# A change to a kernel

A Trainium2 kernel in Tile for eight cores. Each change is traced through the code before it is run; then its result is given, and at the end why.

## The inputs

From the reference program:

~~~python
D_MODEL = 1024
BATCH = 1
SEQ = 1024
DEPTH = 1
CHUNK = 64
D_MIX = D_MODEL
SB_HEADS = 8
SB_HEAD_DIM = 64
D_SB = SB_HEADS * SB_HEAD_DIM
CONV_GROUPS = 8
D_CONV = D_MIX - D_SB
CONV_WIDTH = 3
Q_BLOCK = 128
D_IN_PROJ = 3 * D_SB + 3 * D_CONV
PEER_HEADS = 8
N_KEYS = 128
N_EXPERTS = N_KEYS * N_KEYS
D_KEY = 256
D_HALF = D_KEY // 2
TOPK_HALF = 16
TOPK = 16
TOKEN_BLOCK = 128
EPS = 1e-6
kernel_name = "hymba_stickbreak_shortconv_peer_block"
_drawn_inputs = setup_float32
def setup_float32(seed: int = 0) -> dict:
    key = jax.random.key(0)
    ks = jax.random.split(key, 16)
    f32 = jnp.float32
    def gain(k, n):
        return (1.0 + 0.02 * jax.random.normal(k, (DEPTH, n))).astype(f32)
    return {
        "x": jax.random.normal(ks[0], (BATCH, SEQ, D_MODEL), f32),
        "norm1_g": gain(ks[1], D_MODEL),
        "w_in": jax.random.normal(ks[2], (DEPTH, D_MODEL, D_IN_PROJ), f32) * D_MODEL ** -0.5,
        "q_norm_g": gain(ks[3], SB_HEAD_DIM),
        "k_norm_g": gain(ks[4], SB_HEAD_DIM),
        "conv_w": jax.random.normal(ks[5], (DEPTH, CONV_WIDTH, D_CONV), f32) * CONV_WIDTH ** -0.5,
        "sb_out_g": gain(ks[6], D_SB),
        "conv_out_g": gain(ks[7], D_CONV),
        "w_out": jax.random.normal(ks[8], (DEPTH, D_MIX, D_MODEL), f32) * D_MIX ** -0.5,
        "norm2_g": gain(ks[9], D_MODEL),
        "peer_w_q": jax.random.normal(ks[10], (DEPTH, D_MODEL, PEER_HEADS * D_KEY), f32) * D_MODEL ** -0.5,
        "peer_sub_keys": jax.random.normal(ks[11], (DEPTH, 2, N_KEYS, D_HALF), f32) * D_HALF ** -0.5,
        "peer_u": jax.random.normal(ks[12], (DEPTH, N_EXPERTS, D_MODEL), f32) * D_MODEL ** -0.5,
        "peer_v": jax.random.normal(ks[13], (DEPTH, N_EXPERTS, D_MODEL), f32) * 0.5,
    }
def setup_float32(seed=0):
    import zlib
    import numpy as np
    out = dict(_drawn_inputs(seed))
    spreads = {}
    factors = {'q_norm_g': 11.161,
     'k_norm_g': 15.521,
     'conv_out_g': 2.81,
     'sb_out_g': 5.178,
     'norm2_g': 3.55}
    for name, (base, spread) in spreads.items():
        noise = np.random.default_rng([zlib.crc32(name.encode()), seed]).standard_normal(out[name].shape)
        drawn = base * np.exp(spread * noise) if base else spread * noise
        out[name] = __import__('jax').numpy.asarray(drawn.astype(out[name].dtype))
    for name, factor in factors.items():
        out[name] = (out[name] * factor).astype(out[name].dtype)
    return out
def setup_inputs():
    return {k: jnp.asarray(v).astype(jnp.bfloat16) for k, v in setup_float32(0).items()}
~~~

## The kernel

This version passes the check below.

~~~python
from concourse import mybir, bass
AF = mybir.ActivationFunctionType
OP = mybir.AluOpType
AX = mybir.AxisListType
BF = mybir.dt.bfloat16
F16 = mybir.dt.float16
F32 = mybir.dt.float32
I32 = mybir.dt.int32
GROUPS = [list(range(8))]
EPS = 1e-6
KB = 1024
NH = 2
TH = 512
TO = 64
BIG = 1.0e30
def input_shard_spec():
    cores = ("core_a", "core_b", "hbm")
    return {"peer_u": (None, cores, None), "peer_v": (None, cores, None)}
def kernel(tc, ins, outs):
    nc = tc.nc
    pid = nc.sync.partition_id()
    pida = nc.scalar.partition_id()
    x = ins["x"][0]
    out = outs[0][0]
    E = mybir.EngineType
    big_cm = tc.sbuf_pool(name="big", bufs=1)
    nrm_cm = tc.sbuf_pool(name="nrm", bufs=1)
    ps_cm = tc.psum_pool(name="ps", bufs=8)
    with big_cm as big, nrm_cm as nrm, ps_cm as psp:
        def bt(shape, dt, off, name):
            return big.tile(shape, dt, name=name, offset=off)
        turn = {}
        def rt(shape, dt, offs, name):
            turn[name] = turn.get(name, -1) + 1
            return bt(shape, dt, offs[turn[name] % len(offs)], name)
        def ps(shape=(128, 512), dt=F32, name="b", tag="b"):
            return psp.tile(list(shape), dt, name=name, tag=tag, bufs=3 if tag == "u" else 5)
        def bcast(dst, src, **kw):
            with tc.collective(replica_groups=GROUPS, shared_outs=[dst], sems=1) as cc:
                (r,) = cc.sems
                inc = cc.remote_dma_broadcast_einops(dst, src, remote_sem=r, **kw)
                cc.wait_inc(r, inc, acquire=[dst])
        g1t = nrm.tile([8, 128], BF, name="g1t")
        nc.scalar.dma_start(out=g1t[:], in_=ins["norm1_g"][0].rearrange("(a p) -> a p", p=128))
        xT = bt([128, 8, 1024], BF, 112 * KB, "xT")
        wraw = bt([128, 6, 8, 64], BF, 144 * KB, "wraw")
        wi = ins["w_in"][0].rearrange("(a p) (g c) -> p a g c", p=128, g=6)
        def load_x(n, d):
            nc.sync.dma_start_transpose(out=xT[:, d:d + 2, n * 512:(n + 1) * 512], in_=x[n * 512:(n + 1) * 512, d * 128:(d + 2) * 128])
        for i in range(6):
            nc.scalar.dma_start(out=wraw[:, i], in_=wi[:, :, i, bass.ds(pida * 64, 64)])
            if i < 4:
                load_x(0, 2 * i)
        pidp = nc.gpsimd.partition_id()
        gt = nrm.tile([31, 128], BF, name="gt")
        nc.vector.memset(gt[:], 0.0)
        nc.gpsimd.dma_start(out=gt[16:17, 0:64], in_=ins["q_norm_g"][:, :])
        nc.gpsimd.dma_start(out=gt[17:18, 0:64], in_=ins["k_norm_g"][:, :])
        nc.gpsimd.dma_start(out=gt[28:31, 0:64], in_=ins["conv_w"][0][:, bass.ds(pidp * 64, 64)])
        nc.gpsimd.dma_start(out=gt[0:8, :], in_=ins["norm2_g"][0].rearrange("(a p) -> a p", p=128))
        nc.gpsimd.dma_start(out=gt[8:16, 0:64], in_=ins["sb_out_g"][0].rearrange("(a p) -> a p", p=64))
        nc.gpsimd.dma_start(out=gt[8:16, 64:128], in_=ins["conv_out_g"][0].rearrange("(a p) -> a p", p=64))
        for d in range(0, 8, 2):
            load_x(1, d)
        UT = [bt([128, 8, 1024], BF, 16 * KB * e, f"UT{e}") for e in range(2)]
        def load_u(e, d):
            nc.sync.dma_start_transpose(out=UT[e][:, d:d + 2, :],
                                        in_=ins["peer_u"][0][e * 1024:(e + 1) * 1024, d * 128:(d + 2) * 128])
        wout = bt([128, 8, 1024], BF, 32 * KB, "wout")
        for d in range(0, 8, 2):
            load_u(0, d)
        kT = nrm.tile([128, 2, 128], BF, name="keysT")
        for j in range(2):
            nc.sync.dma_start_transpose(out=kT[:, j, :], in_=ins["peer_sub_keys"][0, j])
        for r in range(0, 8, 4):
            for half in range(2):
                nc.sync.dma_start(out=wout[half * 64:half * 64 + 64, r:r + 4],
                                  in_=ins["w_out"][0][half * 512 + r * 64:half * 512 + (r + 4) * 64, :].rearrange("(r p) d -> p r d", p=64))
        xoT = []
        for h in range(NH):
            t = bt([128, 8, TO], BF, (144 + h) * KB, f"xoT{h}")
            nc.sync.dma_start(out=t[:], in_=xT[:, :, bass.ds(pid * TO + h * TH, TO)])
            xoT.append(t)
        wq = nrm.tile([128, 8, 256], BF, name="wq")
        ones = nrm.tile([128, 128], BF, name="ones")
        nc.vector.memset(ones[:], 1.0)
        blk = nrm.tile([128, 128], BF, name="blk")
        nc.vector.memset(blk[:], 0.0)
        nc.vector.memset(blk[0:64, 0:64], 1.0)
        nc.vector.memset(blk[64:128, 64:128], 1.0)
        idb = nrm.tile([128, 128], BF, name="idb")
        nc.gpsimd.affine_select(out=idb[:], in_=ones[:], pattern=[[1, 128]], base=0,
                                channel_multiplier=-1, compare_op=OP.is_equal, fill=0.0)
        tri = nrm.tile([128, 128], BF, name="tri")
        nc.gpsimd.affine_select(out=tri[:], in_=ones[:], pattern=[[-1, 128]], base=0,
                                channel_multiplier=1, compare_op=OP.is_gt, fill=0.0)
        hid = nrm.tile([128, 128], BF, name="hid")
        nc.gpsimd.tensor_tensor(hid[:], tri[:], idb[:], op=OP.add)
        nc.gpsimd.tensor_scalar(hid[:], hid[:], -BIG, None, op0=OP.mult)
        idf = nrm.tile([128, 128], F32, name="idf")
        nc.gpsimd.tensor_copy(idf[:], idb[:])
        iot = nrm.tile([128, 128], I32, name="iot")
        nc.gpsimd.iota(iot[:], pattern=[[1, 128]], base=0, channel_multiplier=0)
        iotc = nrm.tile([128, 50], I32, name="iotc")
        segs = []
        off = 0
        for a in range(8):
            nb = 16 // (a + 1)
            segs.append((a, off, nb))
            nc.gpsimd.iota(iotc[:, off:off + nb], pattern=[[1, nb]], base=a * 16, channel_multiplier=0)
            off += nb
        nc.gpsimd.iota(iotc[:, off:off + 8], pattern=[[16, 8]], base=8 * 16, channel_multiplier=0)
        tail_off = off
        iotm = nrm.tile([128, 128, 16], BF, name="iotm")
        nc.gpsimd.tensor_copy(iotm[:], iot[:].unsqueeze(2).to_broadcast([128, 128, 16]))
        sel = nrm.tile([128, 4, 128], BF, name="sel")
        nc.gpsimd.memset(sel[:], 0.0)
        def fill_sel():
            nc.vector.tensor_reduce(out=sel[:, 0, 0:16], in_=idb[:].rearrange("p (r i) -> p i r", i=16), axis=AX.X, op=OP.max)
            for m in range(1, 4):
                nc.vector.tensor_copy(sel[:, m, 32 * m:32 * m + 16], sel[:, 0, 0:16])
        epsc = nrm.tile([128, 1], F32, name="epsc")
        nc.vector.memset(epsc[:], EPS)
        pre = nrm.tile([128, 1], F32, name="pre")
        nc.scalar.activation(pre[:], epsc[:], AF.Sqrt)
        warm = ps(name="warm", tag="u")
        N2 = [slice(0, 512), slice(512, 1024)]
        pj = [[ps(name=f"pj{g}{n}", tag="b" if n == 0 else "u") for n in range(2)] for g in range(3)]
        pcs = ps([128, 2, 4, 4], F32, name="pc")
        pc = [pcs[:, 0], pcs[:, 1]]
        wg = [bt([128, 8, 128], F16, (64 + 2 * g) * KB, f"wg{g}") for g in range(3)]
        sq = [bt([128, 1024], BF, (80 + 2 * d) * KB, f"sq{d}") for d in range(8)]
        g1c = nrm.tile([128, 8], F32, name="g1c")
        gc = nrm.tile([128, 31], F32, name="gc")
        gqk = nrm.tile([128, 1], F32, name="gqk")
        def project_one(n, d, g):
            nc.tensor.matmul(pj[g][n][:], wg[g][:, d, :], xT[:, d, N2[n]], start=(d == 0), stop=(d == 7))
        def project(n, d):
            for g in range(3):
                project_one(n, d, g)
        def column_squares(n):
            ds = (1, 3, 5, 6, 7) if n == 0 else range(8)
            for j in range(4):
                for d in ds:
                    c = n * 512 + j * 128
                    nc.tensor.matmul(pc[n][:, j, 0:1], sq[d][:, c:c + 128], ones[:, 0:1], start=(d == ds[0]), stop=(d == 7))
        def square_x(n, d, eng=None):
            (eng or nc.vector).tensor_tensor(sq[d][:, N2[n]], xT[:, d, N2[n]], xT[:, d, N2[n]], op=OP.mult)
        def load_phase():
            for _ in range(6):
                nc.tensor.matmul(warm[:], ones[:], ones[:, 0:1].to_broadcast([128, 512]), start=True, stop=True)
            g1p = ps([128, 8], BF, "g1p", "b")
            nc.tensor.transpose(g1p[:], g1t[:], idb[0:8, 0:8])
            nc.vector.tensor_copy(g1c[:], g1p[:])
            for i in range(6):
                nc.vector.tensor_tensor(wg[i // 2][:, :, (i % 2) * 64:(i % 2) * 64 + 64], wraw[:, i],
                                        g1c[:].unsqueeze(2).to_broadcast([128, 8, 64]), op=OP.mult)
                if 1 <= i <= 3:
                    for d in (2 * i - 2, 2 * i - 1):
                        square_x(0, d)
                    nc.vector.tensor_tensor(sq[d][:, 0:512], sq[d][:, 0:512], sq[d - 1][:, 0:512], op=OP.add)
            for d in range(8):
                project_one(0, d, 0)
            for d in (6, 7):
                nc.scalar.activation(sq[d][:, N2[0]], xT[:, d, N2[0]], AF.Square)
        def gains():
            gp = ps([128, 31], BF, "gp")
            nc.tensor.transpose(gp[:], gt[:], idb[0:31, 0:31])
            nc.vector.tensor_copy(gc[:], gp[:])
            nc.vector.scalar_tensor_tensor(gqk[0:64], gc[0:64, 16:17], 8.0, gc[0:64, 17:18], op0=OP.mult, op1=OP.mult)
            nc.gpsimd.tensor_copy(gob[:], gc[:, 8:16].unsqueeze(2).to_broadcast([128, 8, TO]))
        def rsqrt(dst, xin, tmp):
            nc.vector.tensor_scalar(dst.bitcast(I32), xin.bitcast(I32), -0.5, float(0x5f3759df), op0=OP.mult, op1=OP.add)
            for _ in range(2):
                nc.vector.scalar_tensor_tensor(tmp, dst, -0.5, xin, op0=OP.mult, op1=OP.mult)
                nc.vector.tensor_tensor(tmp, tmp, dst, op=OP.mult)
                nc.vector.scalar_tensor_tensor(dst, tmp, 1.5, dst, op0=OP.add, op1=OP.mult)
        H = slice(64, 128)
        L = slice(0, 64)
        f = []
        for n in range(2):
            o4 = 48 * KB + 8 * KB * n
            f.append(dict(
                sqk=bt([128, 512], BF, (182 + n) * KB, f"sqk{n}"),
                rr=nrm.tile([128, 3, 4], F32, name=f"rr{n}"),
                rk=nrm.tile([128, 4], F32, name=f"rk{n}"),
                wide=bt([128, 4, 2, 64], F32, o4, f"wide{n}"),
                qf=bt([64, 512], F32, o4 + 2 * KB, f"qf{n}"),
                iv=bt([64, 512], F32, o4 + 4 * KB, f"iv{n}"),
                iv2=bt([64, 512], F32, o4 + 6 * KB, f"ivq{n}"),
                q=bt([64, 512], F16, (176 + n) * KB, f"qT{n}"),
                k=bt([64, 512], F16, (178 + n) * KB, f"kN{n}"),
                vx=bt([128, 512], BF, (180 + n) * KB, f"vx{n}"),
                bc=bt([128, 512], BF, (150 + n) * KB, f"bc{n}"),
                v=bt([128, 4, 64], BF, 72 * KB + 512 * n, f"vs{n}"),
                u0=bt([128, 512], F32, 160 * KB + 8 * KB * n, f"u0{n}"),
                u=bt([128, 514], F32, 162 * KB + 8 * KB * n, f"uu{n}"),
                y=bt([128, 512], F32, 164 * KB + 8 * KB * n + 512, f"y{n}"),
                mixed=bt([128, TH], BF, (73 + n) * KB, f"mixed{n}")))
        mixed = [f[n]["mixed"] for n in range(2)]
        def squares(n):
            t = f[n]
            nc.scalar.activation(t["sqk"][:], pj[0][n][:], AF.Square)
        def pc_squares(n):
            t = f[n]
            for j in range(4):
                nc.tensor.matmul(pc[n][:, j, 1:3], t["sqk"][:, j * 128:(j + 1) * 128], blk[:, 0:128:64], start=True, stop=True)
        def evac_k(n):
            if n == 0:
                nc.vector.tensor_copy(f[n]["k"][:], pj[0][n][H])
            else:
                nc.scalar.copy(f[n]["k"][:], pj[0][n][H])
        def evac_x(n):
            nc.scalar.copy(f[n]["vx"][:], pj[1][n][:])
        def evac_b(n):
            nc.scalar.copy(f[n]["bc"][:], pj[2][n][:])
            nc.scalar.activation(f[n]["iv2"][:], f[n]["iv"][:], AF.Square)
            nc.gpsimd.tensor_tensor(f[n]["u0"][L], f[n]["vx"][H], f[n]["bc"][H], op=OP.mult)
        def evac_q(n):
            nc.scalar.activation(f[n]["qf"][:], pj[0][n][L], AF.Identity, scale=gqk[L])
        def norms(n):
            t = f[n]
            rr = t["rr"]
            rx = rr if n == 0 else nrm.tile([128, 3, 4], F32, name="rx")
            nc.vector.tensor_scalar(rx[:, 0], pc[n][:, :, 0], 1.0 / 1024, EPS, op0=OP.mult, op1=OP.add)
            for i in (1, 2):
                nc.vector.scalar_tensor_tensor(rx[:, i], rx[:, 0], 64 * EPS, pc[n][:, :, i], op0=OP.mult, op1=OP.add)
            if n == 0:
                nc.scalar.activation(rr[:], rr[:], AF.Sqrt)
                nc.vector.reciprocal(rr[:], rr[:])
                nc.scalar.activation(pre[:], epsc[:], AF.Softplus)
            else:
                rs = nrm.tile([128, 3, 4], F32, name="rs")
                rsqrt(rr[:], rx[:], rs[:])
        def spread(n):
            t = f[n]
            rr = t["rr"]
            nc.vector.tensor_copy(t["wide"][:], rr[:, 0:2].rearrange("p i j -> p j i").unsqueeze(3).to_broadcast([128, 4, 2, 64]))
            nc.vector.tensor_scalar(t["rk"][:], rr[:, 2], -1.0, None, op0=OP.mult)
        def row_spread(n):
            t = f[n]
            wide = t["wide"]
            row = ps(name="row")
            for j in range(4):
                nc.tensor.matmul(row[:, j * 128:(j + 1) * 128], wide[:, j].rearrange("p i c -> p (i c)"), idf[:], start=True, stop=True)
            t["row"] = row
        def scaled_q(n):
            t = f[n]
            nc.vector.tensor_tensor(t["q"][:], t["qf"][:], t["row"][H], op=OP.mult)
        def scaled_iv(n):
            t = f[n]
            nc.scalar.copy(t["iv"][:], t["row"][L])
        def evac_v(n):
            t = f[n]
            vp = ps([128, 4, 64], BF, "vp")
            for j in range(4):
                nc.tensor.transpose(vp[:, j, :], t["vx"][L, j * 128:(j + 1) * 128], idb[0:64, 0:64])
            nc.vector.tensor_tensor(t["v"][:], vp[:], t["rr"][:, 0].unsqueeze(2).to_broadcast([128, 4, 64]), op=OP.mult)
        def conv_a(n):
            t = f[n]
            u = t["u"]
            nc.gpsimd.tensor_tensor(u[L, 2:514], t["u0"][L], t["iv2"][:], op=OP.mult)
            if n == 0:
                nc.gpsimd.memset(u[L, 0:2], 0.0)
            else:
                nc.gpsimd.tensor_copy(u[L, 0:2], f[0]["u"][L, 512:514])
            nc.gpsimd.tensor_scalar(t["y"][L], u[L, 2:514], gc[L, 30:31], None, op0=OP.mult)
            nc.gpsimd.tensor_tensor(t["u0"][L], t["bc"][L], t["iv"][:], op=OP.mult)
        def conv_tap(n, w):
            t = f[n]
            u, y = t["u"], t["y"]
            nc.vector.scalar_tensor_tensor(y[L], u[L, w:512 + w], gc[L, 28 + w:29 + w], y[L], op0=OP.mult, op1=OP.add)
        def conv_out(n):
            t = f[n]
            nc.vector.tensor_tensor(t["mixed"][H, :], t["y"][L], t["u0"][L], op=OP.mult)
        l2 = [bt([128, 512], F32, (96 + 2 * j) * KB, f"l2{j}") for j in range(8)]
        at = [dict(S=None, z={}, cols={}, a={}, o=None) for _ in range(2)]
        def att_z(q, j):
            A = at[q]
            c0 = max(0, 128 * j - 512 * q)
            N = 512 - c0
            A["cols"][j] = (c0, N)
            diag = j >= 4 * q
            z = ps(name="z")
            nc.tensor.matmul(z[:, :N], f[j // 4]["k"][:, (j % 4) * 128:(j % 4) * 128 + 128], f[q]["q"][:, c0:512],
                             start=True, stop=not diag)
            if diag:
                nc.tensor.matmul(z[:, 0:128], idb[:], hid[:], start=False, stop=True)
            A["z"][j] = z
        def att_step(q, j):
            A = at[q]
            c0, N = A["cols"][j]
            z, S = A["z"][j], A["S"]
            sp = rt([128, 512], F16, [128 * KB, 129 * KB, 75 * KB, 76 * KB], "sp")
            nc.scalar.activation(sp[:, c0:512], z[:, :N], AF.Softplus, scale=f[j // 4]["rr"][:, 2, j % 4:j % 4 + 1])
            nc.scalar.activation(l2[j][:, :N], z[:, :N], AF.Softplus, scale=f[j // 4]["rk"][:, j % 4:j % 4 + 1])
            C = ps(name="C")
            nc.tensor.matmul(C[:, :N], tri[:], sp[:, c0:512], start=True, stop=(S is None))
            if S is not None:
                c0p = A["c0p"]
                nc.tensor.matmul(C[:, c0p - c0:N], ones[:], S[:, c0p:512], start=False, stop=True)
            if j > 0:
                S2 = rt([128, 512], BF, [131 * KB, 132 * KB, 133 * KB], "S")
                if S is None:
                    nc.vector.tensor_copy(S2[:, c0:512], sp[:, c0:512])
                else:
                    if c0p > c0:
                        nc.vector.tensor_copy(S2[:, c0:c0p], sp[:, c0:c0p])
                    nc.vector.tensor_tensor(S2[:, c0p:512], sp[:, c0p:512], S[:, c0p:512], op=OP.add)
                A["S"] = S2
                A["c0p"] = c0
            nc.vector.tensor_tensor(l2[j][:, :N], l2[j][:, :N], C[:, :N], op=OP.add)
        def att_exp(q, j):
            A = at[q]
            c0, N = A["cols"][j]
            a = rt([128, 512], BF, [134 * KB, 135 * KB, 130 * KB, 77 * KB], "a")
            nc.scalar.activation(a[:, c0:512], l2[j][:, :N], AF.Exp, scale=-1.0)
            A["a"][j] = a
        def att_o(q, j):
            A = at[q]
            c0, N = A["cols"][j]
            if A["o"] is None:
                A["o"] = ps(name="o")
            nc.tensor.matmul(A["o"][0:64, c0:512], f[j // 4]["v"][:, j % 4, :], A["a"][j][:, c0:512], start=(j == 0), stop=(j == 4 * q + 3))
        def attend(q):
            nc.vector.tensor_copy(mixed[q][0:64, :], at[q]["o"][0:64, :])
        gob = nrm.tile([128, 8, TO], BF, name="gob")
        h2T = [bt([128, 8, 8, TO], BF, (64 + 8 * h) * KB, f"h2T{h}") for h in range(NH)]
        x1n = [bt([128, 1024], F32, (176 + 4 * h) * KB, f"x1n{h}") for h in range(NH)]
        x1q = bt([128, 8, 4, 32], F32, 184 * KB, "x1p")
        nc.gpsimd.memset(x1q[:], 0.0)
        x1p = [x1q, x1q]
        po = [{} for _ in range(NH)]
        def post_send(h):
            mr = bt([128, 8, TO], BF, 137 * KB, "mr")
            bcast(mr[:], mixed[h][:].rearrange("p (s t) -> p s t", s=8), rearrange="R p S t -> S p R t")
            po[h]["mr"] = mr
        def post_square(h):
            mr = po[h]["mr"]
            msq = bt([128, 8, TO], BF, 138 * KB, "msq")
            nc.vector.tensor_tensor(msq[:], mr[:], mr[:], op=OP.mult)
            mp = ps(name="mp", tag="u" if h == 0 else "b")
            for r in range(8):
                nc.tensor.matmul(mp[:, :TO], blk[:], msq[:, r, :], start=(r == 0), stop=(r == 7))
            mg = bt([128, 8, TO], F16, 139 * KB, "mg")
            nc.vector.tensor_tensor(mg[:], mr[:], gob[:], op=OP.mult)
            po[h].update(mp=mp, mg=mg)
        def post_norm(h, inside=lambda: None):
            mp, mg = po[h]["mp"], po[h]["mg"]
            mx = bt([128, TO], F32, 152 * KB, "mx")
            ms = bt([128, TO], F32, 152 * KB + 256, "ms")
            im = nrm.tile([128, TO], F32, name="im")
            nc.vector.tensor_scalar(mx[:], mp[:, :TO], 1.0 / 512, EPS, op0=OP.mult, op1=OP.add)
            inside()
            rsqrt(im[:], mx[:], ms[:])
            mn = bt([128, 8, TO], F16, 136 * KB, "mn")
            nc.vector.tensor_tensor(mn[:], mg[:], im[:].unsqueeze(1).to_broadcast([128, 8, TO]), op=OP.mult)
            po[h]["mn"] = mn
        def post_out(h, inside=lambda: None):
            mn = po[h]["mn"]
            xp = ps([128, 8, TO], F32, name="xp", tag="u" if h == 0 else "b")
            for d in range(8):
                if d == 4:
                    inside()
                for r in range(8):
                    nc.tensor.matmul(xp[:, d, :], wout[:, r, d * 128:(d + 1) * 128], mn[:, r, :], start=(r == 0), stop=(r == 7))
            po[h]["xp"] = xp
        def post_add(h):
            xp = po[h]["xp"]
            x1 = bt([128, 8, TO], F32, 140 * KB, "x1")
            xs = bt([128, 8, TO], BF, 142 * KB, "xs")
            for dd in (slice(0, 4), slice(4, 8)):
                nc.vector.tensor_tensor(x1[:, dd], xp[:, dd], xoT[h][:, dd], op=OP.add)
                nc.vector.tensor_tensor(xs[:, dd], x1[:, dd], x1[:, dd], op=OP.mult)
            np_ = ps(name="np", tag="u" if h == 0 else "b")
            for d in range(8):
                nc.tensor.matmul(np_[:, :TO], ones[:], xs[:, d, :], start=(d == 0), stop=(d == 7))
            xg = bt([128, 8, TO], F32, 112 * KB, "xg")
            nc.vector.tensor_tensor(xg[:], x1[:], gc[:, 0:8].unsqueeze(2).to_broadcast([128, 8, TO]), op=OP.mult)
            nx = bt([128, TO], F32, 152 * KB, "nx")
            ns = bt([128, TO], F32, 152 * KB + 256, "ns")
            iv2 = nrm.tile([128, TO], F32, name="iv2")
            nc.vector.tensor_scalar(nx[:], np_[:, :TO], 1.0 / 1024, EPS, op0=OP.mult, op1=OP.add)
            rsqrt(iv2[:], nx[:], ns[:])
            ho = bt([128, 8, TO], BF, 143 * KB, "ho")
            nc.vector.tensor_tensor(ho[:], xg[:], iv2[:].unsqueeze(1).to_broadcast([128, 8, TO]), op=OP.mult)
            nc.gpsimd.tensor_copy(x1p[h][:, :, :, 0:16], x1[:].rearrange("p d (m i) -> p d m i", m=4))
            bcast(h2T[h][:], ho[:], repeat="R p a t -> S p R a t")
        def x1_natural(h):
            for n in range(2):
                xt = ps([128, 4, 128], F32, name="xt")
                for d in range(4):
                    nc.tensor.transpose(xt[:, d, :], x1p[h][:, n * 4 + d].rearrange("p m i -> p (m i)"), idf[:])
                nc.scalar.copy(x1n[h][:, N2[n]], xt[:].rearrange("p a b -> p (a b)"))
        prs = [None] * NH
        def router(h):
            qT = bt([128, 2, 512], F16, 144 * KB, "qT")
            enc = bt([128, 4, 2, 128], I32, 146 * KB, "enc")
            cand = bt([128, 4, 50], F32, 150 * KB, "cand")
            ra = bt([128, 4, 16, 16], BF, 151 * KB, "ra")
            rb = bt([128, 4, 16, 16], F32, 153 * KB, "rb")
            tmp = bt([128, 2, 128], F32, 157 * KB, "tmp")
            for m in range(2):
                qp = ps(name="qp")
                for d in range(8):
                    nc.tensor.matmul(qp[:], wq[:, d, m * 128:(m + 1) * 128], h2T[h][:, :, d, :], start=(d == 0), stop=(d == 7))
                nc.scalar.copy(qT[:, m, :], qp[:])
            vv = nrm.tile([128, 4, 2, 16], F32, name="vv")
            for t in range(4):
                spx = ps([128, 2, 128], F32, "spx")
                for j in range(2):
                    nc.tensor.matmul(spx[:, j, :], qT[:, j, t * 128:(t + 1) * 128], kT[:, j, :], start=True, stop=True)
                nc.vector.scalar_tensor_tensor(enc[:, t], spx[:].bitcast(I32), -128,
                                               iot[:].unsqueeze(1).to_broadcast([128, 2, 128]),
                                               op0=OP.bitwise_and, op1=OP.bitwise_or)
                for j in range(2):
                    ev = enc[:, t, j, :].bitcast(F32)
                    nc.vector.max(vv[:, t, j, 0:8], ev)
                    nc.vector.match_replace(tmp[:, j, :], vv[:, t, j, 0:8], ev, -3.0e38)
                    nc.vector.max(vv[:, t, j, 8:16], tmp[:, j, :])
            ii = nrm.tile([128, 4, 2, 16], I32, name="ii")
            nc.vector.tensor_scalar(ii[:], vv[:].bitcast(I32), 127, None, op0=OP.bitwise_and)
            ib = nrm.tile([128, 4, 2, 16], BF, name="ib")
            nc.vector.tensor_copy(ib[:], ii[:])
            for a, o, nb in segs:
                nc.vector.tensor_tensor(cand[:, :, o:o + nb], vv[:, :, 0, a:a + 1].to_broadcast([128, 4, nb]),
                                        vv[:, :, 1, 0:nb], op=OP.add)
            nc.vector.tensor_tensor(cand[:, :, tail_off:tail_off + 8], vv[:, :, 0, 8:16],
                                    vv[:, :, 1, 0:1].to_broadcast([128, 4, 8]), op=OP.add)
            ci = cand[:].bitcast(I32)
            nc.vector.scalar_tensor_tensor(ci, ci, -256, iotc[:].unsqueeze(1).to_broadcast([128, 4, 50]),
                                           op0=OP.bitwise_and, op1=OP.bitwise_or)
            top = nrm.tile([128, 4, 16], F32, name="top")
            for t in range(4):
                nc.vector.max(top[:, t, 0:8], cand[:, t, :])
                nc.vector.match_replace(tmp[:, 0, 0:50], top[:, t, 0:8], cand[:, t, :], -3.0e38)
                nc.vector.max(top[:, t, 8:16], tmp[:, 0, 0:50])
            pk = nrm.tile([128, 3, 4, 16], F32, name="pk")
            pos = nrm.tile([128, 4, 16], I32, name="pos")
            posb = nrm.tile([128, 4, 16], BF, name="posb")
            for j in range(2):
                if j == 0:
                    nc.vector.tensor_scalar(pos[:], top[:].bitcast(I32), 240, 4, op0=OP.bitwise_and, op1=OP.logical_shift_right)
                else:
                    nc.vector.tensor_scalar(pos[:], top[:].bitcast(I32), 15, None, op0=OP.bitwise_and)
                nc.vector.tensor_copy(posb[:], pos[:])
                for t in range(4):
                    nc.vector.tensor_tensor(ra[:, t], posb[:, t].unsqueeze(1).to_broadcast([128, 16, 16]),
                                            iotm[:, 0:16, :], op=OP.is_equal)
                    nc.vector.tensor_tensor(rb[:, t], ra[:, t], ib[:, t, j, :].unsqueeze(2).to_broadcast([128, 16, 16]), op=OP.mult)
                    nc.vector.tensor_reduce(out=pk[:, j, t, :], in_=rb[:, t].rearrange("p a k -> p k a"), axis=AX.X, op=OP.add)
            ex = nrm.tile([128, 4, 16], F32, name="ex")
            sm = nrm.tile([128, 4], F32, name="sm")
            nc.vector.tensor_tensor(ex[:], top[:], top[:, :, 0:1].to_broadcast([128, 4, 16]), op=OP.subtract)
            nc.scalar.activation(ex[:], ex[:], AF.Exp)
            nc.vector.tensor_reduce(out=sm[:], in_=ex[:], axis=AX.X, op=OP.add)
            nc.vector.reciprocal(sm[:], sm[:])
            nc.vector.tensor_tensor(pk[:, 2], ex[:], sm[:].unsqueeze(2).to_broadcast([128, 4, 16]), op=OP.mult)
            pkb = nrm.tile([128, 3, 4, 16], BF, name="pkb")
            nc.vector.tensor_copy(pkb[:], pk[:])
            pr = bt([16, 8, 3, TO], BF, 146 * KB, "prsend")
            for j in range(3):
                pp = ps([16, 512], BF, "pp")
                for t in range(4):
                    nc.tensor.transpose(pp[:, t * 128:(t + 1) * 128], pkb[:, j, t, :], idb[:])
                nc.scalar.copy(pr[:, :, j, :], pp[:].rearrange("k (s t) -> k s t", s=8))
            pb = nrm.tile([128, 3, TO], BF, name="pb", bufs=2)
            bcast(pb[:], pr[:], rearrange="R k S j t -> S (R k) j t")
            return pb
        Gr = [bt([128, 8, 16, TO], BF, (128 + 16 * h) * KB, f"Gr{h}") for h in range(NH)]
        def gates(h, pb):
            Gs = bt([128, 8, 16, TO], BF, 112 * KB, "Gs")
            gv = Gs[:].rearrange("p c i t -> p t (c i)")
            for c in range(TO // 16):
                ts = slice(c * 16, c * 16 + 16)
                A = bt([128, 128, 16], BF, (160 + 8 * (c % 2)) * KB, "ohA")
                B = bt([128, 128, 16], BF, (164 + 8 * (c % 2)) * KB, "ohB")
                nc.vector.tensor_tensor(A[:], iotm[:], pb[:, 0, ts].unsqueeze(1).to_broadcast([128, 128, 16]), op=OP.is_equal)
                nc.vector.tensor_tensor(B[:], iotm[:], pb[:, 1, ts].unsqueeze(1).to_broadcast([128, 128, 16]), op=OP.is_equal)
                nc.vector.tensor_tensor(B[:], B[:], pb[:, 2, ts].unsqueeze(1).to_broadcast([128, 128, 16]), op=OP.mult)
                for t4 in range(4):
                    g = ps([128, 4, 128], F32, "g")
                    for i in range(4):
                        t = t4 * 4 + i
                        nc.tensor.matmul(g[:, i, :], B[:, :, t], A[:, :, t], start=True, stop=True)
                    nc.scalar.copy(gv[:, c * 16 + t4 * 4:c * 16 + t4 * 4 + 4, :], g[:])
            bcast(Gr[h][:], Gs[:], rearrange="R p S i t -> S p R i t")
        W = [[bt([128, TH], BF, (80 + 16 * h + i) * KB, f"W{h}_{i}") for i in range(16)] for h in range(NH)]
        def up(h):
            for i in range(16):
                u = ps(name="u", tag="u")
                for d in range(8):
                    nc.tensor.matmul(u[:], UT[i // 8][:, d, (i % 8) * 128:(i % 8 + 1) * 128],
                                     h2T[h][:, :, d, :].rearrange("p r (m t) -> p m r t", t=16), start=(d == 0), stop=(d == 7))
                nc.scalar.activation(W[h][i][:], u[:], AF.Gelu)
        def weigh(h):
            for i in range(16):
                wv = W[h][i][:].rearrange("p (m r t) -> p m r t", m=4, r=8)
                nc.vector.tensor_tensor(wv, wv, Gr[h][:, :, i, :].rearrange("p r (m t) -> p m r t", t=16), op=OP.mult)
        def part_tile(h, m):
            return bt([128, 1024], BF, (64 + 2 * m) * KB, f"part{h}{m}")
        def down(h, m, V, part):
            for n in range(2):
                yp = ps(name=f"yp{n}", tag="u")
                for i in range(16):
                    nc.tensor.matmul(yp[:], W[h][i][:, m * 128:(m + 1) * 128], V[i // 4][:, i % 4, N2[n]],
                                     start=(i == 0), stop=(i == 15))
                if n == 0:
                    nc.scalar.copy(part[:, N2[n]], yp[:])
                else:
                    nc.vector.tensor_copy(part[:, N2[n]], yp[:])
        def total(h, m, rcv, fin):
            q = slice(32 * m, 32 * m + 16)
            for n in range(2):
                fp = ps(name="fp")
                nc.tensor.matmul(fp[:], sel[:, m, :], rcv[:, N2[n]], start=True, stop=True)
                nc.vector.tensor_tensor(fin[q, N2[n]], fp[q, :], x1n[h][q, N2[n]], op=OP.add)
        def store(h, m, fall):
            q = slice(32 * m, 32 * m + 16)
            nc.sync.dma_start(out=out[h * TH:(h + 1) * TH, :].rearrange("(r k p) d -> p k r d", p=16, k=4)[:, m], in_=fall[q])
        with tc.manual_schedule(engines={E.Activation, E.DVE, E.PE, E.Pool, E.SP}):
            load_phase()
            for d in range(8):
                square_x(1, d, nc.gpsimd)
            squares(0)
            gains()
            column_squares(0)
            pc_squares(0)
            evac_q(0)
            norms(0)
            spread(0)
            evac_k(0)
            for d in range(8):
                project_one(0, d, 1)
            evac_x(0)
            row_spread(0)
            scaled_q(0)
            scaled_iv(0)
            evac_v(0)
            for j in (3, 2, 1):
                att_z(0, j)
            att_step(0, 3)
            for d in range(4):
                project_one(0, d, 2)
            att_step(0, 2)
            att_z(0, 0)
            for d in range(4, 8):
                project_one(0, d, 2)
            att_step(0, 1)
            evac_b(0)
            conv_a(0)
            for d in range(4):
                project_one(1, d, 0)
            att_step(0, 0)
            for d in range(4, 8):
                project_one(1, d, 0)
            conv_tap(0, 1)
            conv_tap(0, 0)
            for j in (3, 2, 1, 0):
                att_exp(0, j)
            conv_out(0)
            column_squares(1)
            for j in (0, 1, 2, 3):
                att_o(0, j)
            squares(1)
            attend(0)
            post_send(0)
            for d in range(0, 8, 2):
                load_u(1, d)
            pc_squares(1)
            evac_q(1)
            evac_k(1)
            for d in range(8):
                project_one(1, d, 1)
            evac_x(1)
            norms(1)
            post_square(0)
            spread(1)
            row_spread(1)
            scaled_iv(1)
            post_norm(0, lambda: scaled_q(1))
            for j in (7, 6, 5, 4):
                att_z(1, j)
            post_out(0, lambda: att_step(1, 7))
            post_add(0)
            for d in range(8):
                project_one(1, d, 2)
            evac_v(1)
            att_step(1, 6)
            att_step(1, 5)
            att_step(1, 4)
            evac_b(1)
            nc.sync.dma_start(out=wq[:], in_=ins["peer_w_q"][0].rearrange("(a p) c -> p a c", p=128)[:, :, bass.ds(pid * 256, 256)])
            for j in (3, 2, 1, 0):
                att_z(1, j)
            for j in (3, 2, 1, 0):
                att_step(1, j)
            conv_a(1)
            for j in range(8):
                att_exp(1, j)
                att_o(1, j)
            conv_tap(1, 1)
            conv_tap(1, 0)
            conv_out(1)
            attend(1)
        x1_natural(0)
        post_send(1)
        post_square(1)
        post_norm(1)
        post_out(1)
        post_add(1)
        x1_natural(1)
        V = [bt([128, 4, 1024], BF, (32 + 8 * q) * KB, f"V{q}") for q in range(4)]
        vsrc = ins["peer_v"][0].rearrange("(g p) d -> p g d", p=128)
        with tc.manual_schedule(engines={E.SP}):
            for q in range(16):
                nc.sync.dma_start(out=V[q // 4][:, q % 4], in_=vsrc[:, q])
        fill_sel()
        pb0 = router(0)
        gates(0, pb0)
        up(0)
        pb1 = router(1)
        gates(1, pb1)
        up(1)
        weigh(0)
        weigh(1)
        part0 = bt([128, 4, 1024], BF, 64 * KB, "part0")
        rcv0 = bt([128, 4, 1024], BF, 72 * KB, "rcv0")
        for m in range(4):
            down(0, m, V, part0[:, m])
        bcast(rcv0[:], part0[:], rearrange="R (S i) m d -> S (R i) m d")
        fin0 = bt([128, 1024], BF, 16 * KB, "fin0")
        fall0 = bt([128, 8, 1024], BF, 0, "fall0")
        parts = [bt([128, 1024], BF, (18 + 2 * m) * KB, f"part1{m}") for m in range(4)]
        rcvs = [bt([128, 1024], BF, (112 + 2 * m) * KB, f"rcv1{m}") for m in range(4)]
        fins = [bt([128, 1024], BF, (120 + 2 * m) * KB, f"fin1{m}") for m in range(4)]
        fall1 = bt([128, 8, 1024], BF, 144 * KB, "fall1")
        def finish(m):
            q = slice(32 * m, 32 * m + 16)
            total(1, m, rcvs[m], fins[m])
            bcast(fall1[q], fins[m][q], repeat="R p d -> S p R d")
            store(1, m, fall1)
        for m in range(4):
            down(1, m, V, parts[m])
            bcast(rcvs[m][:], parts[m][:], rearrange="R (S i) d -> S (R i) d")
            if m == 0:
                for n in range(2):
                    fp = ps(name="fp")
                    for k in range(4):
                        nc.tensor.matmul(fp[:], sel[:, k, :], rcv0[:, k, N2[n]], start=(k == 0), stop=(k == 3))
                    nc.vector.tensor_tensor(fin0[:, N2[n]], fp[:], x1n[0][:, N2[n]], op=OP.add)
                bcast(fall0[:], fin0[:], repeat="R p d -> S p R d")
                for k in range(4):
                    store(0, k, fall0)
            else:
                finish(m - 1)
        finish(3)
~~~

## The check

Each version is built for the chip and then run in the instruction-level simulator with its race detector on. The run must end, and the outputs must be finite and agree with the reference within bounds. A version can fail by a data race, a semaphore race, a deadlock, NaN or inf, wrong values, a read of memory that it has not written, or a refusal by the build. The simulator fills memory that was never written with NaN and refuses most reads of bytes that still belong to an earlier tile. Tile gives a tile its slot at its first write; tiles of one tag take their slots in the order in which the code first writes them, while other ready work may be reordered; a deadlock over slots is found when the kernel is built. The race detector takes semaphore waits and drains, with what follows from them, as order. Queue order serves between TensorE's matmuls and transposes, except in the row-tile case below; on another engine it does not order a compute instruction's write after an earlier compute instruction's read, whatever the distance. It also counts as data races, when nothing orders them, two engines on one PSUM bank and 32-partition quadrant, reads included; two matmuls from different row tiles of one tiling mode into one bank and quadrant; and two Pool instructions in which different Q7 cores both read or both write the same 16 partitions, the cores being counted from each operand's start partition. A wait on an engine's compute instruction covers its earlier compute instructions. Most reads of SBUF or PSUM bytes last written under another tensor's name are refused, padding included.

## Change 1, to the kernel above

~~~diff
--- before.py
+++ after.py
@@ -347,8 +347,8 @@
             po[h].update(mp=mp, mg=mg)
         def post_norm(h, inside=lambda: None):
             mp, mg = po[h]["mp"], po[h]["mg"]
-            mx = bt([128, TO], F32, 152 * KB, "mx")
-            ms = bt([128, TO], F32, 152 * KB + 256, "ms")
+            mx = bt([128, TO], F32, (152 if h == 0 else 127) * KB, "mx")
+            ms = bt([128, TO], F32, (152 if h == 0 else 127) * KB + 256, "ms")
             im = nrm.tile([128, TO], F32, name="im")
             nc.vector.tensor_scalar(mx[:], mp[:, :TO], 1.0 / 512, EPS, op0=OP.mult, op1=OP.add)
             inside()
@@ -377,8 +377,8 @@
                 nc.tensor.matmul(np_[:, :TO], ones[:], xs[:, d, :], start=(d == 0), stop=(d == 7))
             xg = bt([128, 8, TO], F32, 112 * KB, "xg")
             nc.vector.tensor_tensor(xg[:], x1[:], gc[:, 0:8].unsqueeze(2).to_broadcast([128, 8, TO]), op=OP.mult)
-            nx = bt([128, TO], F32, 152 * KB, "nx")
-            ns = bt([128, TO], F32, 152 * KB + 256, "ns")
+            nx = bt([128, TO], F32, (152 if h == 0 else 127) * KB + 512, "nx")
+            ns = bt([128, TO], F32, (152 if h == 0 else 127) * KB + 768, "ns")
             iv2 = nrm.tile([128, TO], F32, name="iv2")
             nc.vector.tensor_scalar(nx[:], np_[:, :TO], 1.0 / 1024, EPS, op0=OP.mult, op1=OP.add)
             rsqrt(iv2[:], nx[:], ns[:])
@@ -394,10 +394,10 @@
                 nc.scalar.copy(x1n[h][:, N2[n]], xt[:].rearrange("p a b -> p (a b)"))
         prs = [None] * NH
         def router(h):
-            qT = bt([128, 2, 512], F16, 144 * KB, "qT")
+            qT = bt([128, 2, 512], F16, 124 * KB, "qT")
             enc = bt([128, 4, 2, 128], I32, 146 * KB, "enc")
             cand = bt([128, 4, 50], F32, 150 * KB, "cand")
-            ra = bt([128, 4, 16, 16], BF, 151 * KB, "ra")
+            ra = bt([128, 4, 16, 16], BF, 158 * KB, "ra")
             rb = bt([128, 4, 16, 16], F32, 153 * KB, "rb")
             tmp = bt([128, 2, 128], F32, 157 * KB, "tmp")
             for m in range(2):
@@ -619,10 +619,10 @@
         pb0 = router(0)
         gates(0, pb0)
         up(0)
+        weigh(0)
         pb1 = router(1)
         gates(1, pb1)
         up(1)
-        weigh(0)
         weigh(1)
         part0 = bt([128, 4, 1024], BF, 64 * KB, "part0")
         rcv0 = bt([128, 4, 1024], BF, 72 * KB, "rcv0")
~~~

### Trace

1. The hunks.
 - `post_norm`: for h=1, `mx` and `ms` move from 152 KiB to 127 KiB and 127 KiB+256. h=0 is unchanged.
 - `post_add`: `nx` and `ns` go to +512 and +768 of the same base, 152 KiB for h=0 and 127 KiB for h=1.
 - `router`: `qT` goes from 144 to 124 KiB, and `ra` from 151 to 158 KiB.
 - Main sequence: `weigh(0)` now stands before `router(1)`. No PSUM tag, shape or explicit semaphore changes.

2. Sizes. `mx`, `ms`, `nx` and `ns` are 64·4 = 256 bytes each. The four fill exactly 1 KiB: 152–153 KiB for h=0, 127–128 KiB for h=1. They no longer overlap one another. The last byte of `ns` at h=1 is just below 128 KiB, where `sp` begins.

3. Is 152–153 KiB free at h=0? `wraw` is 6·8·64·2 = 6 KiB, so it ends at 150. `bc1` is 1 KiB at 151, ending at 152. `u0` begins at 160. Nothing else is live there before the router. The new `nx` has fewer predecessors than before, so the manually ordered DVE queue gains no wait.

4. Does `mx` at 127 KiB hit a live `xT` (112–128 KiB, where 126–128 is d=7)? The last reads of `xT` are the `project_one(1, d, 2)` matmuls. They sit in the manual schedule before `attend(1)`, and `post_norm(1)` needs `mixed[1]` from that `attend`. The first write of `mx` waits for the release of `xT`, whose readers do not depend on `mx`. That order has no cycle.

5. Two tiles named `mx` at different offsets: is each read under its own tile? `mx[:]` is written by the `tensor_scalar` and read by `rsqrt` in the same call; `ms` is written first by `scalar_tensor_tensor`. `nx` and `ns` follow the same pattern. All reads are preceded by writes in the same tile.

6. `qT` is 2·512·2 = 2 KiB, so 124–126 KiB. It lies inside `Gs`, which is 8·16·64·2 = 16 KiB at 112–128. In the first trip `qT`(0) is written by `nc.scalar.copy(qT[:, m, :], qp[:])` and read by the `spx` matmuls. `Gs`(0) needs `pb0`, which needs those reads, so that order is forced by data.

7. Could `qT`(1) take 124 KiB before `Gs`(0) and trap it? `qp` of `router(1)` has tag "b" with 5 buffers, and so has each `g`. `gates(0)` makes 4·4 = 16 `g` tiles first. The sixth needs a slot that only a copy into `gv`, that is into `Gs`, gives back. So `Gs`(0) is first written before `qp`(1). `qT`(1) then waits for the broadcast out of `Gs`(0), which needs nothing of `router(1)`. `Gs`(1) follows `qT`(1) through `pb1`.

8. Could `Gs`(0) precede the h=1 `nx`, `ns`? `nx` reads `np`(1), which is tag "b" and first written before `qp`(0). `router(0)` then has a long DVE chain before any gate, while `nx` needs only `np`. `xg` at 112 KiB already meets the same `Gs` there. A scheduler that delayed `nx` past all of that would go against priority order; only a small doubt remains.

9. `ra` is 4·256·2 = 2 KiB, so 158–160 KiB. `tmp` is 1 KiB at 157–158, `rb` 4 KiB at 153–157, and `ohA` starts at 160. All neighbours touch without overlap. `cand` is 4·50·4 = 800 bytes at 150. `ra` stays inside `Gr[1]` (144–160), as `rb` and `tmp` do. `Gr[1]` is declared through `shared_outs=[dst]`, so its remote write must take the range after the local router tiles; `gates(1)` comes after `router(1)` on every core.

10. `weigh(0)` moved. It reads `W[0][i]` (80–96 KiB), written by the Gelu in `up(0)`, and `Gr[0]` (128–144 KiB), filled by the broadcast of `gates(0)`; both come earlier in code. It writes `W[0]` in place, and `down(0)` reads it later. Could DVE blocked there hold up a peer? The broadcast it awaits is sent by every core in `gates(0)`, before any `router(1)`, and `up(0)` needs only `UT` and `h2T[0]`. No wait leads back to `router(1)`. Each product is still applied once.

11. Late reuse: `rcvs` 112–120 and `fins` 120–128 follow `Gs`(1), itself after `qT`(1). The end of that chain is as before.

12. Weighing: no fault found. The riskiest new access is `qT` of `router(1)` inside `Gs`; it is closed by `g = ps([128, 4, 128], F32, "g")` with five slots, which puts `Gs`(0) first. A pass is the forecast, the residue being scheduler order over the fixed offsets.

Verdict before the run: it passes the check (chance of passing: 86 in 100).

### Result

The version passed the check.

## Why change 1 passed

A near version deadlocked:

~~~text
concourse.bass_interp.DeadlockException: Deadlock detected!
Tile V0_989 (needed by I-995, InstDMACopy from kernel.py::617) is waiting for a slot of tag 'offset=32768 bytes=8192 bufs=1 align_bytes=32' of pool 'big' (bufs=1); live tiles on the bytes of that tag's free slots: wout_137.
Tile mx_576 (needed by I-579, InstTensorScalarPtr from kernel.py::353) is waiting for a slot of tag 'offset=130048 bytes=256 bufs=1 align_bytes=32' of pool 'big' (bufs=1); live tiles on the bytes of that tag's free slots: xT_109.
If tiles on the same bytes must be live at the same time, give one of them other bytes, for example with offset= or a larger ring window.
[cut]
~~~

From that version to this one:

~~~diff
--- before.py
+++ after.py
@@ -348,6 +348,6 @@
         def post_norm(h, inside=lambda: None):
             mp, mg = po[h]["mp"], po[h]["mg"]
-            mx = bt([128, TO], F32, 127 * KB, "mx")
-            ms = bt([128, TO], F32, 127 * KB + 256, "ms")
+            mx = bt([128, TO], F32, (152 if h == 0 else 127) * KB, "mx")
+            ms = bt([128, TO], F32, (152 if h == 0 else 127) * KB + 256, "ms")
             im = nrm.tile([128, TO], F32, name="im")
             nc.vector.tensor_scalar(mx[:], mp[:, :TO], 1.0 / 512, EPS, op0=OP.mult, op1=OP.add)
@@ -378,6 +378,6 @@
             xg = bt([128, 8, TO], F32, 112 * KB, "xg")
             nc.vector.tensor_tensor(xg[:], x1[:], gc[:, 0:8].unsqueeze(2).to_broadcast([128, 8, TO]), op=OP.mult)
-            nx = bt([128, TO], F32, 127 * KB + 512, "nx")
-            ns = bt([128, TO], F32, 127 * KB + 768, "ns")
+            nx = bt([128, TO], F32, (152 if h == 0 else 127) * KB + 512, "nx")
+            ns = bt([128, TO], F32, (152 if h == 0 else 127) * KB + 768, "ns")
             iv2 = nrm.tile([128, TO], F32, name="iv2")
             nc.vector.tensor_scalar(nx[:], np_[:, :TO], 1.0 / 1024, EPS, op0=OP.mult, op1=OP.add)
~~~

The easiest place to break was the scratch tile `mx` of `post_norm` at h=0. `xT` is one tile of 8·1024·2 bytes = 16 KiB, 112–128 KiB, and is held until its last reader.

Inside the manual schedule `post_norm(0, ...)` and `post_out(0, ...)` stand before the loop `project_one(1, d, 2)`, which still reads `xT`. With `mx` at 127 KiB, its write waits for those matmuls. They are queued on the PE behind the `xp` matmuls of `post_out(0)`, which read `mn`, which needs `im`, computed from `mx`: a cycle.

The near version's message says so: `mx_576` waits at offset 130048, that is 127·1024, with `xT_109` live. `V0_989` waiting on `wout_137` is likely a consequence, since `post_out` reads `wout`.

`(152 if h == 0 else 127) * KB` breaks the cycle. At h=0 the tile lies at 152 KiB, above `bc1`, which ends there. At h=1, `post_norm(1)` follows `attend(1)`, after the last `xT` read, so 127 KiB is safe. The rule, a tile takes its slot at first write and only when earlier holders of the bytes are released, comes from the message and the stated check.

`xg` at 112 KiB also waits for `xT` at h=0, but harmlessly: the `project_one(1, d, 2)` matmuls do not need `xg`.

On a chip. No chip run of this version is shown, and a pass in the simulator leaves that open.

The trace in hindsight. The forecast was right. Steps 3 and 4 decided it: 152 KiB free at h=0, and `xT` finished before h=1. Neither spelled out that 127 KiB at h=0 would have closed a cycle, nor that `xg` at h=0 waits on `xT`.

Step 10 is false in "`up(0)` needs only `UT` and `h2T[0]`": each of its 16 trips also needs one of three "u" slots and 1 KiB at 80–96 KiB, formerly `sq`. Its conclusion stands.

The result settles, for this build, the doubt left in step 8 about `Gs`(0) and the h=1 tiles, which rested on a guess about priority order.

To carry over. When a scratch tile moves onto another tile's bytes and its function is called for several halves, check for each call in a manual schedule whether the old tile's last reader stands behind work that needs the scratch.
